# A change to a kernel

A Trainium2 kernel in raw Bass. Each change is traced through the code before it is run; then its result is given, and at the end why.

## The inputs

From the reference program:

~~~python
D_MODEL = 1024
BATCH = 1
SEQ = 1024
DEPTH = 1
DEC_BATCH = 8
DEC_SEQ = 16
PAST_LEN = 1024
CHUNK = 64
N_HEADS = 8
HEAD_DIM = 64
ATTN_W = N_HEADS * HEAD_DIM
N_IDX_HEADS = 8
IDX_DIM = 64
TOPK_MAX = 256
CONV_CH = 512
CONV_K = 31
FFN_HIDDEN = -(-8 * D_MODEL // (3 * 256)) * 256
NUM_BUCKETS = 32
MAX_DISTANCE = 128
Q_BLOCK = 128
EPS = 1e-6
NEG = -1e30
IN_SIZES = (ATTN_W, ATTN_W, ATTN_W, N_IDX_HEADS * IDX_DIM, IDX_DIM, N_IDX_HEADS, 2 * CONV_CH, D_MODEL, D_MODEL)
IN_COLS = 3 * ATTN_W + N_IDX_HEADS * IDX_DIM + IDX_DIM + N_IDX_HEADS + 2 * CONV_CH + 2 * D_MODEL
kernel_name = "hybrid_dsa_conformer_stream_step"
_drawn_inputs = setup_inputs
def setup_inputs(seed: int = 0) -> dict:
    key = jax.random.key(seed)
    ks = jax.random.split(key, 26)
    f32 = jnp.float32
    def nrm(k, shape, scale):
        return jax.random.normal(k, shape, f32) * scale
    def gain(k, shape):
        return 1.0 + 0.05 * jax.random.normal(k, shape, f32)
    return {
        "x_prompt": nrm(ks[0], (BATCH, SEQ, D_MODEL), 1.0),
        "x_sample": nrm(ks[1], (DEC_BATCH, DEC_SEQ, D_MODEL), 1.0),
        "cache_k": nrm(ks[2], (DEPTH, DEC_BATCH, PAST_LEN, N_HEADS, HEAD_DIM), 1.0),
        "cache_v": nrm(ks[3], (DEPTH, DEC_BATCH, PAST_LEN, N_HEADS, HEAD_DIM), 1.0),
        "cache_idx_k": nrm(ks[4], (DEPTH, DEC_BATCH, PAST_LEN, IDX_DIM), 1.0),
        "state_conv": nrm(ks[5], (DEPTH, DEC_BATCH, CONV_K - 1, CONV_CH), 0.5),
        "rel_bias": nrm(ks[6], (NUM_BUCKETS, N_HEADS), 0.5),
        "norm_mix_g": gain(ks[7], (DEPTH, D_MODEL)),
        "w_in": nrm(ks[8], (DEPTH, D_MODEL, IN_COLS), D_MODEL ** -0.5),
        "q_norm_g": gain(ks[9], (DEPTH, HEAD_DIM)),
        "k_norm_g": gain(ks[10], (DEPTH, HEAD_DIM)),
        "idx_k_norm_g": gain(ks[11], (DEPTH, IDX_DIM)),
        "conv_dw_w": nrm(ks[12], (DEPTH, CONV_K, 1, CONV_CH), CONV_K ** -0.5),
        "conv_dw_b": nrm(ks[13], (DEPTH, CONV_CH), 0.02),
        "conv_ln_g": gain(ks[14], (DEPTH, CONV_CH)),
        "conv_ln_b": nrm(ks[15], (DEPTH, CONV_CH), 0.02),
        "w_conv_out": nrm(ks[16], (DEPTH, CONV_CH, D_MODEL), CONV_CH ** -0.5),
        "w_attn_out": nrm(ks[17], (DEPTH, ATTN_W, D_MODEL), ATTN_W ** -0.5),
        "w_out": nrm(ks[18], (DEPTH, D_MODEL, D_MODEL), D_MODEL ** -0.5),
        "norm_ffn_g": gain(ks[19], (DEPTH, D_MODEL)),
        "w_ffn_gate": nrm(ks[20], (DEPTH, D_MODEL, FFN_HIDDEN), D_MODEL ** -0.5),
        "w_ffn_up": nrm(ks[21], (DEPTH, D_MODEL, FFN_HIDDEN), D_MODEL ** -0.5),
        "w_ffn_down": nrm(ks[22], (DEPTH, FFN_HIDDEN, D_MODEL), FFN_HIDDEN ** -0.5),
    }
def setup_inputs(seed=0):
    import zlib
    import numpy as np
    out = dict(_drawn_inputs(seed))
    spreads = {}
    factors = {'q_norm_g': 8.0, 'conv_dw_b': 4.082, 'conv_ln_g': 2.869, 'conv_ln_b': 7.909}
    for name, (base, spread) in spreads.items():
        noise = np.random.default_rng([zlib.crc32(name.encode()), seed]).standard_normal(out[name].shape)
        drawn = base * np.exp(spread * noise) if base else spread * noise
        out[name] = __import__('jax').numpy.asarray(drawn.astype(out[name].dtype))
    for name, factor in factors.items():
        out[name] = (out[name] * factor).astype(out[name].dtype)
    return out
~~~

## The kernel

This version passes the check below. Parts that the changes do not touch are left out, as marked.

~~~python
import math
from contextlib import ExitStack
import itertools
import numpy as np
import concourse.bass as bass
from concourse import mybir
F32 = mybir.dt.float32
F32R = mybir.dt.float32r
I32 = mybir.dt.int32
U16 = mybir.dt.uint16
U8 = mybir.dt.uint8
ALU = mybir.AluOpType
ACT = mybir.ActivationFunctionType
AX = mybir.AxisListType
P = 128
D = 1024
NP = 1024
NS, QS = 8, 16
PAST = 1024
NTOK = NP + NS * QS
NT = NTOK // P
PB = NP // P
G = 384
NG = NTOK // G
H, HD = 8, 64
HP = H // 2
AW = H * HD
CH = 512
CT = CH // P
CK = 31
HIST = CK - 1
FF = -(-8 * D // (3 * 256)) * 256
FT = FF // P
KD = D // P
# ... lines 35 to 39 left out
LS = PAST + NS * QS
# ... lines 41 to 44 left out
UP = HIST + NP
US = HIST + QS
NSEL = PB - 1
UW = UP + NS * US
SLAB = 53184
CONVO = 17088
# ... lines 51 to 76 left out
    def wait(self, but=0):
# ... lines 78 to 82 left out
def build(nc, A, O):
    with ExitStack() as ctx:
# ... lines 85 to 90 left out
        def take(n, off=None):
            if off is None:
                off = at[0]
                at[0] += n
            return place(n, off, F32)
# ... lines 96 to 101 left out
        def bank(b, n=512, w=1):
            return ps[:, 512 * b:512 * (b + w - 1) + n]
# ... lines 104 to 113 left out
        delta = take(QS)
# ... lines 115 to 119 left out
        iwS = small[:, 64:72]
# ... lines 121 to 138 left out
        hT = take(KD * NTOK).rearrange("p (t k c) -> p t k c", t=NT, k=KD)
# ... lines 140 to 144 left out
        scoreS = take(LS)
        uT = take(CT * UW).rearrange("p (j t) -> p j t", j=CT)
        o_w = at[0]
        iqT = take(HP * NTOK, o_q).rearrange("p (c t) -> p c t", c=HP)
        wiq = take(KD * IDXC, o_k).rearrange("p (k c) -> p k c", k=KD)
        xb = take(3 * D, o_w).rearrange("p (s d) -> p s d", s=3)
        hb = take(3 * D, o_w + 3 * D).rearrange("p (s d) -> p s d", s=3)
        o = o_w + 6 * D
        ikcT = take(4 * PAST, o_w + 8 * PAST).rearrange("p (s t) -> p s t", s=4)
        o += 6 * PAST
        ikT = take(NTOK, o)
        o += NTOK
        rl = take(2 * LS, o_w + CONVO + NTOK).rearrange("p (s t) -> p s t", s=2)
# ... lines 158 to 174 stand in the diff
        o = o_gmix + 3 * LS // 4
        thr = place(NSEL, o, I32)
        flip = place(NSEL, o + 8, I32)
        cnt = take(NSEL, o + 16)
        rest = take(NSEL, o + 24)
        kvec = take(2, o + 32)
        diff = take(2, o + 40)
        least = take(2, o + 48)
        assert NSEL <= 8 and o + 50 <= o_gmix + D
        signs = place(LS, o_gmix + LS // 2, U8)
        thrf = thr.bitcast(F32)
        hhi = take_r(KD * NTOK, o_w).rearrange("p (t k c) -> p t k c", t=NT, k=KD)
        hlo = take_r(KD * NTOK, o_h).rearrange("p (t k c) -> p t k c", t=NT, k=KD)
        wcol = take(4 * KD * P, o_k).rearrange("p (s k c) -> p s k c", s=4, k=KD)
        wcollo = take_r(4 * KD * P, o_k).rearrange("p (s k c) -> p s k c", s=4, k=KD)
        wcolhi = take_r(4 * KD * P, o_q).rearrange("p (s k c) -> p s k c", s=4, k=KD)
# ... lines 191 to 212 left out
        NLOG = (PB - 2) * H
# ... lines 214 to 244 left out
        NIQ, NIB = KD + 1, HP + 1
# ... lines 246 to 329 left out
        def S(name):
            if name not in s:
                s[name] = sem(name)
            return s[name]
        block = ctx.enter_context(nc.Block())
        def tok(t, n=P):
            return bass.ds(t * n, n)
# ... lines 337 to 339 left out
        before = {10: 0, 13: 1, 16: 2, 19: 3, 22: 4, 25: 5, 27: 6, 29: 7}
# ... lines 341 to 364 left out
        def step(i, kind):
# ... lines 366 to 374 left out
        NSIGN = 2
# ... lines 376 to 391 left out
            return 7 * (2 * c + m) + at + 1 if m < 2 else 14 * m + 2 * at + c + 1
        def activated(i, what, c):
            at = ("22", "11", "12", "21").index(what)
            return 4 * c + at + 1 if i == 0 else 8 * i + 2 * at + c + 1
        def multiplied(i, what, c):
# ... lines 397 to 402 stand in the diff
        @block.sync
        def _(sp):
            def const(dst, src):
                sp.dma_start(dst, src).then_inc(S("const_in"), 16)
            sp.dma_start(ident, A["ident"]).then_inc(S("first_in"), 16)
            sp.dma_start(gmix, A["norm_mix_g"].partition_broadcast(P)).then_inc(S("first_in"), 16)
            for j in range(3):
                sp.dma_start(xb[:, j], A["x"][tok(j), :]).then_inc(S(f"x_in{j}"), 16)
# ... lines 411 to 424 left out
                const(st[0:120, c], A["state"][120 * c:120 * c + 120, :])
            with sp.Fori(1, NG) as i:
                for j in range(3):
                    sp.wait_ge(S("h_made"), i * 3 + j - 2)
                    sp.dma_start(xb[:, j], A["x"][tok(i * 3 + j), :]).then_inc(S(f"x_in{j}"), 16)
# ... lines 430 to 437 stand in the diff
            sp.dma_start(A["iw_scr"], iwN[:, NT - 1]).then_inc(S("iw_out"), 16)
            sp.wait_ge(S("iw_out"), 16)
            for h in range(H):
# ... lines 441 to 460 stand in the diff
            for m in range(4, 12):
                sp.wait_ge(S("col_done"), NG * (m - 3))
                col_in(m // 4, m % 4)
            so = O["conv_sample"].rearrange("(s t) c -> s t c", s=NS)
            sp.dma_start(so[:, 0:HIST - QS], A["state"].rearrange("(s t) c -> s t c", s=NS)[:, QS:HIST])\
                .then_inc(S("out_state"), 16)
            sp.wait_ge(S("uo_made"), 2)
            sp.dma_start(so[:, HIST - QS:HIST], uo).then_inc(S("out_state"), 16)
            sp.dma_start(O["conv_prompt"], ut[0:HIST]).then_inc(S("out_state"), 16)
            for t in range(12, NCOL):
                sp.wait_ge(S("col_done"), NG * (t - 3))
                col_in(t // 4, t % 4)
                if t == NCOL - 4:
                    sp.wait_ge(S("mask_made"), 1)
                    sp.dma_start(A["mask_scr"], scoreS).then_inc(S("mask_out"), 16)
            sp.wait_ge(S("col_done"), NG * NCOL)
# ... lines 477 to 496 left out
            for h in range(H):
                r = slice(h * QS, (h + 1) * QS)
                sp.dma_start(biasS[r, PAST - P:PAST], skewed(h)[0:QS, 0:P]).then_inc(S("near_in"), 16)
# ... lines 500 to 516 left out
            def mask_in(st_):
                if st_ >= 2:
                    sp.wait_ge(S("biased"), unit_s[st_ - 2] + 1)
                sp.dma_start(maskS[st_ % 2], A["mask_scr"][st_ * QS:(st_ + 1) * QS].unsqueeze(0)
                             .to_broadcast([H, QS, LS])).then_inc(S(f"maskS_in{st_ % 2}"), 16)
# ... lines 522 to 591 left out
            def down_in(n):
# ... lines 593 to 599 left out
                sp.dma_start(fraw[n % 4], f_scr[ct][:, tok(g, G)]).then_inc(S(f"tile_in{n % 4}"), 16)
# ... lines 601 to 612 left out
            def y_out(g):
                for tt in range(3):
                    sp.wait_ge(S("y_made"), g * 6 + tt * 2 + 2)
                    sp.dma_start(O["y"][tok(g * 3 + tt), :], ys[:, tt]).then_inc(S(f"y_out{tt}"), 16)
# ... lines 617 to 622 left out
            for tt in range(3):
                for f in range(2):
                    r = slice(512 * f, 512 * f + 512)
                    sp.wait_ge(S("y_made"), (NG - 1) * 6 + tt * 2 + f + 1)
                    sp.dma_start(O["y"][tok((NG - 1) * 3 + tt), r], ys[:, tt, r]).then_inc(S(f"y_out{tt}"), 16)
            sp.wait_ge(S("ik_out"), 16)
# ... lines 629 to 633 left out
        def _(pe):
            mm = nc.tensor.matmul
# ... lines 636 to 640 left out
            def turn_h(i):
                for j in range(3):
                    pe.wait_ge(S("h_made"), i * 3 + j + 1)
                    if i:
                        pe.wait_ge(S("hT_made"), (i * 3 + j - 2) * 2)
                        pe.wait_ge(S("h_high"), x_high(i - 1, j))
# ... lines 647 to 650 left out
            def indexer(i):
                for p, c in enumerate(blocks):
                    if not (i == 0 and p < 2):
                        pe.wait_ge(S("iq_made"), i * NIB + p - 1)
                    if p == 0:
                        pe.wait_ge(S("h_split"), 3 * i + NIQ + 3 if i else 3 + 1)
                    dst = bank(6 + (i * NIB + p) % 2, G) if c < HP else bank(6 + (i * NIB + p) % 2, G)[0:72]
                    for k in range(KD):
                        if i == 0 and p == 1:
                            pe.wait_ge(S("h_split"), 3 + 1 + k + 1)
# ... lines 661 to 667 left out
                    if p == 1 and i + 1 == NG:
                        pe.wait_ge(S("iq_made"), i * NIB + 1)
                        pe.wait_ge(S("hT_made"), 2 * NT)
                        pe.wait_ge(S("h_high"), x_high(i, 2))
# ... lines 672 to 677 left out
            mm(bank(7, RN)[0:H], relb[0:NB], onehot[0:NB]).then_inc(S("bias_done"), 1)
# ... lines 679 to 682 left out
            for c in range(2):
                for j in range(CT):
                    l = nc.tensor.transpose(bank(c)[:, j * P:j * P + 120], st[0:120, c, j * P:(j + 1) * P],
                                            ident[0:120, 0:120])
            l.then_inc(S("state_turned"), 1)
            pe.wait_ge(S("iq_made"), NG * NIB)
            pe.wait_ge(S("ikn_made"), 2)
            for t in range(NT):
# ... lines 691 to 747 stand in the diff
            for j in range(CT):
                nc.tensor.transpose(bank(6)[:, j * P:(j + 1) * P], us[:, j], ident)
            for j in range(CT):
                l = nc.tensor.transpose(bank(7)[0:HIST, j * P:(j + 1) * P], uT[:, j, NP:NP + HIST], ident)
            l.then_inc(S("u_turned"), 1)
            for m in range(2, 4):
                columns(2, m)
            with pe.Fori(3, NCOL // 4) as i:
                for m in range(4):
                    columns(i, m)
            pe.wait_ge(S("col_evac"), NG * NCOL)
# ... lines 759 to 795 left out
            def layer_sums(k, c):
                if k == 0:
                    pe.wait_ge(S("conv_made"), CT)
                    if c:
                        pe.wait_ge(S("d_made"), CT * c)
                else:
# ... lines 802 to 804 left out
                    else:
                        pe.wait_ge(S("d_made"), CT * NG)
# ... lines 807 to 812 left out
            def logits(i, p):
                b, c = pairs[p]
                L = (b + 1) * P
# ... lines 816 to 997 left out
        def _(act):
# ... lines 999 to 1005 left out
            def turned_h(i):
                for j in range(3):
                    act.wait_ge(S("h_turned"), i * 3 + j + 1)
                    for c in range(2):
                        ac(hT[:, i * 3 + j:i * 3 + j + 1, 4 * c:4 * c + 4],
                           bank(2 * j + c).rearrange("p (o k t) -> p o k t", o=1, k=4), ACT.Copy).then_inc(S("hT_made"), 1)
                    if i >= 2:
                        act.wait_ge(S("iq_done"), (i - 1) * (HP + 1))
                    ac(xhi[i % 2][:, j], bank(2 * j, w=2).rearrange("p (k t) -> p k t", k=KD), ACT.Copy)\
                        .then_inc(S("h_high"), 1)
            def weights_high():
                act.wait_ge(S("wiq_in"), 64)
                ac(wikwhi, wikw, ACT.Copy).then_inc(S("h_high"), 1)
                for k in range(KD):
                    ac(wiqhi[:, k], wiq[:, k], ACT.Copy).then_inc(S("h_high"), 1)
# ... lines 1021 to 1023 left out
            for i in range(NG):
                if i + 1 < NG:
                    x_squares(i + 1)
                for p, c in enumerate(blocks):
                    act.wait_ge(S("iq_done"), i * NIB + p + 1)
# ... lines 1029 to 1032 left out
                    l.then_inc(S("iq_made"), 1)
                    if p == 1 and i + 1 < NG:
                        turned_h(i + 1)
                    if p == 1 and i + 1 == NG:
                        act.wait_ge(S("ik_turned"), 1)
                        ac(ikwN[:, 0:5], bank(2, 360).rearrange("p (t c) -> p t c", c=72), ACT.Copy)\
                            .then_inc(S("ikwN_made"), 1)
                        ac(ikwN[:, 5:9], bank(3, 288).rearrange("p (t c) -> p t c", c=72), ACT.Copy)\
                            .then_inc(S("ikwN_made"), 1)
            act.wait_ge(S("state_turned"), 1)
            for c in range(2):
                ac(uT[:, :, UP:].rearrange("p j (s t) -> p j s t", s=NS)[:, :, 4 * c:4 * c + 4, 0:HIST],
                   bank(c).rearrange("p (j t) -> p j t", j=CT)[:, :, 0:120].rearrange("p j (s t) -> p j s t", s=4),
                   ACT.Copy).then_inc(S("state_made"), 1)
            act.wait_ge(S("ik_turned"), 2)
# ... lines 1048 to 1085 stand in the diff
                    ac(signs[:, 0:L], sc, ACT.Sign, scale=-1.0, bias=thrf[:, n:n + 1], accum_out=cnt[:, n:n + 1])\
                        .then_inc(S("signs_made"), 1)
            def columns(t, glu):
                i, m = divmod(t, 4)
                e = m % 2
                if glu and t >= 2:
# ... lines 1092 to 1100 stand in the diff
                        l = ac(gb[:, e, tok(c, G)], bank(3 * (1 - e) + c, G), ACT.Sigmoid)
                    l.then_inc(S("col_evac"), 1)
                if not glu:
                    act.wait_ge(S("col_evac"), (t + 1) * NG)
                    act.dma_start(A["gate_scr"][bass.ds(t - NGLU, 1)].rearrange("o p t -> p (o t)"), gb[:, e])\
                        .then_inc(S(f"rows_out{e}"), 16)
            def qkv_high(f):
                act.wait_ge(S(f"wqkv_in{f % 2}"), 16 * (f // 2 + 1))
                ac(wqhi[f], wraw_[f], ACT.Copy).then_inc(S("qkv_high"), 1)
            for t in range(NCOL):
                columns(t, t < NGLU)
                if t == NGLU + 1:
                    act.wait_ge(S("u_turned"), 1)
                    ac(uo, bank(6), ACT.Copy).then_inc(S("uo_made"), 1)
                    ac(ut[0:HIST], bank(7)[0:HIST], ACT.Copy).then_inc(S("uo_made"), 1)
# ... lines 1116 to 1139 left out
            def turned(q):
                f, t = divmod(q, NT)
                act.wait_ge(S("qk_turned"), q + 1)
                if f < 2:
                    act.dma_start(O["k"][tok(t), HW * f:HW * f + HW], qn[:, q % 3]).then_inc(S(f"k_out{q % 3}"), 16)
                dst = (kT if f < 2 else qT)[:, 2 * (f % 2):2 * (f % 2) + 2, tok(t)]
                src = bank(4 + q % 3, HW).rearrange("p (c t) -> p c t", c=2)
                if f < 2:
                    ac(dst, src, ACT.Copy).then_inc(S("turn_made"), 1)
                else:
                    ac(dst, src, ACT.Copy, scale=qg).then_inc(S("turn_made"), 1)
            def values(t):
                act.wait_ge(S("qkv_done"), 5 * NT + t + 1)
                ac(vN[:, t, 0:HW], qkv_bank(4 * NT + t), ACT.Copy).then_inc(S("vN_low"), 1)
                ac(vN[:, t, HW:AW], qkv_bank(5 * NT + t), ACT.Copy).then_inc(S("vN_made"), 1)
                act.wait_ge(S("vN_low"), t + 1)
                act.wait_ge(S("vN_made"), t + 1)
                act.dma_start(O["v"][tok(t), :], vN[:, t]).then_inc(S(f"v_out{t % 3}"), 16)
            act.wait_ge(S("mask_made"), NSEL)
# ... lines 1159 to 1172 left out
            def layer_norm(k, c):
                if k == 0:
                    act.wait_ge(S("d_made"), CT * (c + 1))
                    if c >= 2:
                        act.wait_ge(S("sqsum_done"), c - 1)
                    ac(sqc[:, c % 2], cT[:, :, tok(c, G)], ACT.Square).then_inc(S("sq_made"), 1)
                else:
                    act.wait_ge(S("mask_out"), 16)
                    act.wait_ge(S("sqsum_done"), c + 1)
                    ac(std[:, tok(c, G)], bank(6, G), ACT.Copy).then_inc(S("std_made"), 1)
# ... lines 1183 to 1318 left out
            def first_product(m, c):
# ... lines 1320 to 1325 left out
                ac(p1t[c] if m % 2 else hidden_block(0, c, 0), bank(4 * c, TH), ACT.Copy).then_inc(S("p1_made"), 1)
# ... lines 1327 to 1361 left out
            for n in range(NG * FT):
# ... lines 1363 to 1369 left out
                ac(fhi[n % 4], fraw[n % 4], ACT.Copy).then_inc(S("w_high"), 1)
                ac(wdhi[n % 4], wdraw[n % 4], ACT.Copy).then_inc(S("w_high"), 1)
        @block.vector
        def _(dve):
            ve = nc.vector
            def low(lo, x, hi):
                return ve.tensor_tensor(lo, x, hi.bitcast(F32), ALU.subtract)
# ... lines 1377 to 1385 left out
            def x_low(i):
                for j in range(3):
                    dve.wait_ge(S("h_high"), x_high(i, j))
                    low(xlo[i % 2][:, j], hT[:, i * 3 + j], xhi[i % 2][:, j]).then_inc(S("h_split"), 1)
# ... lines 1390 to 1393 left out
            ve.tensor_scalar(brow[0:H], bank(7, RN)[0:H], bfar[0:H], None, ALU.subtract).then_inc(S("brow_made"), 1)
            dve.wait_ge(S("h_high"), 3 + 1)
            low(wikwlo, wikw, wikwhi).then_inc(S("h_split"), 1)
            for k in range(KD):
                dve.wait_ge(S("h_high"), 3 + 1 + k + 1)
                low(wiqlo[:, k], wiq[:, k], wiqhi[:, k]).then_inc(S("h_split"), 1)
# ... lines 1400 to 1403 left out
            ve.tensor_scalar(iwN, ikwN[:, :, HD:72], ISC, None, ALU.mult).then_inc(S("iw_made"), 1)
            ch.link(ve.tensor_tensor(ikn[:, :, 0:HD], ikwN[:, :, 0:HD], ikwN[:, :, 0:HD], ALU.mult))
            ve.tensor_reduce(ssq[:, 0:NT], ikn[:, :, 0:HD], AX.X, ALU.add).then_inc(S("ssik_made"), 1)
            dve.wait_ge(S("rik_made"), 1)
            ch.link(ve.tensor_tensor(ikwN[:, :, 0:HD], ikwN[:, :, 0:HD],
                                     rsq[:, 0:NT].unsqueeze(2).to_broadcast([P, NT, HD]), ALU.mult))
            for c in range(2):
                ve.tensor_tensor(ikn[:, :, 64 * c:64 * c + 64], ikwN[:, :, 0:HD],
                                 ikg.unsqueeze(1).to_broadcast([P, NT, HD]), ALU.mult).then_inc(S("ikn_made"), 1)
            dve.wait_ge(S("iq_done"), NG * NIB)
            ch.add(ve.memset(uT[:, :, 0:HIST], 0.0))
            n = 0
            dve.wait_ge(S("iw_made"), 1)
            for b in range(2, PB):
                L = (b + 1) * P
                if b == 4:
# ... lines 1420 to 1426 stand in the diff
                    w = iwN[:, b, h:h + 1]
                    if h == 0:
                        l = ve.tensor_scalar(score[b], rl[:, n % 2, 0:L], w, None, ALU.mult)
                    else:
# ... lines 1431 to 1440 stand in the diff
                        ch.wait(1)
                    ch.add(ve.tensor_scalar(hits[j % 2][:, 0:L], sc, thrf[:, n:n + 1], None, op, ALU.add,
                                            accum_out=cnt[:, n:n + 1]))
                ch.wait()
            tiles = list(enumerate(select))
# ... lines 1446 to 1452 stand in the diff
                count(ALU.is_ge, tiles[own])
                value = -1.0 if bit == 31 else float(1 << bit)
                ch.add(ve.tensor_scalar(flip[:, own], cnt[:, own], float(TOPK), value, ALU.is_lt, ALU.mult))
                dve.wait_ge(S("signs_made"), NSIGN * (32 - bit))
                ch.link(ve.tensor_tensor(diff, cnt[:, other], kvec, ALU.subtract))
                ch.link(ve.tensor_scalar(flip[:, other], diff, 0.0, value, ALU.is_gt, ALU.mult))
# ... lines 1459 to 1465 left out
            dve.wait_ge(S("u_made"), 2 * CT)
# ... lines 1467 to 1477 left out
            for i, n in enumerate([NSEL - 1] + list(range(NSEL - 1))):
                sc, L = select[n]
# ... lines 1480 to 1486 left out
                ve.scalar_tensor_tensor(sc, hit[:, 0:L], NEG, sc, ALU.mult, ALU.add).then_inc(S("mask_made"), 1)
            dve.wait_ge(S("u_turned"), 1)
            dve.wait_ge(S("u_made"), 2 * CT)
# ... lines 1490 to 1503 left out
            def qkv_low(f):
                dve.wait_ge(S("qkv_high"), f + 1)
                low(wqlo[f], wraw_[f], wqhi[f]).then_inc(S("qkv_split"), 1)
# ... lines 1507 to 1520 left out
            def less_mean(c):
                dve.wait_ge(S("csum_done"), c + 1)
                for j in range(CT):
                    ve.scalar_tensor_tensor(cT[:, j, tok(c, G)], bank(6, G), -1.0 / CH, cT[:, j, tok(c, G)],
                                            ALU.mult, ALU.add).then_inc(S("d_made"), 1)
            def over_std(j):
# ... lines 1527 to 1529 left out
                else:
                    ve.tensor_tensor(cT[:, j - NG], cT[:, j - NG], std, ALU.mult).then_inc(S("dn_made"), 1)
            def normalize(unit):
# ... lines 1533 to 1536 left out
                ve.tensor_scalar(p, p, rc[:, e:e + 1], None, ALU.mult).then_inc(S("p_made"), 1)
            def bias_max(dst, src, add, e, start):
                return ve.tensor_tensor_reduce(dst, src, add, -1.0, start, ALU.add, ALU.min, nmx[:, e:e + 1])
            def diagonal(st_):
# ... lines 1541 to 1545 left out
                for par in range(2):
                    r = slice(64 * par, 64 * par + 64)
                    t = slice(NP + st_ * QS, NP + (st_ + 1) * QS)
                    ve.tensor_copy(q[r, :, QS * par:QS * par + QS], qT[r, :, t]).then_inc(S("qbd_made"), 1)
            def biased(unit):
# ... lines 1551 to 1561 left out
                e, L = n % 4, (b + 1) * P
# ... lines 1563 to 1820 left out
            def down_low(n, f):
                dve.wait_ge(S("w_high"), NPROD * NMAT + 2 * n + 1 + f)
                lo, x, hi = ((flo, fraw, fhi), (wdlo, wdraw, wdhi))[f]
                low(lo[n % 4], x[n % 4], hi[n % 4]).then_inc(S("w_split"), 1)
# ... lines 1825 to 1873 left out
        def _(pool):
            gp = nc.gpsimd
# ... lines 1876 to 1882 left out
            def norm_group(i):
                for j in range(3):
                    pool.wait_ge(S("ss_made"), i * 3 + j + 1)
                    ch.link(gp.tensor_tensor(ms[:, j:j + 1], ss[:, j:j + 1], per_d, ALU.mult))
                    ch.link(gp.tensor_tensor(ms[:, j:j + 1], ms[:, j:j + 1], epsc, ALU.add))
                    gp.tensor_tensor(rstd[:, j:j + 1], ms[:, j:j + 1], mhalf[:, 0:1], ALU.pow)\
# ... lines 1889 to 1891 left out
                ch.loop(i - 1, 6)
                norm_group(i)
            ch.done(NG - 1)
            pool.wait_ge(S("const_in"), 16 * NCONST)
            ch.link(gp.tensor_scalar(qg, qg, HD ** -0.5, 0.0, ALU.mult, ALU.add))
# ... lines 1897 to 1915 stand in the diff
                if t < NGLU and t % 2:
                    j = t // 2
                    pool.wait_ge(S("col_evac"), NG * (t + 1))
                    a, b = (v.rearrange("p c t -> p (c t)") for v in (acopy, sigb))
                    gp.tensor_tensor(uT[:, j, HIST:UP], a[:, 0:NP], b[:, 0:NP], ALU.mult).then_inc(S("u_made"), 1)
                    gp.tensor_tensor(uSamp[:, j, :, HIST:US], a[:, NP:NTOK].rearrange("p (s q) -> p s q", s=NS),
                                     b[:, NP:NTOK].rearrange("p (s q) -> p s q", s=NS), ALU.mult)\
                        .then_inc(S("u_made"), 1)
                if t == NGLU - 1:
                    pool.wait_ge(S("u_made"), 2 * CT)
# ... lines 1926 to 1928 left out
            def inverse_norm(q):
# ... lines 1930 to 1934 left out
                gp.tensor_tensor(rsq[:, r], msq[:, r], mhalf[:, 0:4], ALU.pow).then_inc(S("rsq_made"), 1)
            def gain(q):
# ... lines 1937 to 1941 left out
                gp.tensor_tensor(qn[:, q % 3], raw[:, q % 3], kg[:, HW * f:HW * f + HW],
                                 ALU.mult).then_inc(S("qn_made"), 1)
# ... lines 1944 to 1949 left out
            pool.wait_ge(S("near_in"), 16 * 3 * H)
            for i in range(len(steps)):
                if step(i, "prompt") is not None:
                    for n in (2 * step(i, "prompt"), 2 * step(i, "prompt") + 1):
# ... lines 1954 to 1956 left out
                        if b < 2:
                            ch.link(gp.tensor_copy(nb[n % 2], near[:, h]))
                            gp.memset(nb[n % 2][0:CHUNK, 2 * P - CHUNK:2 * P], NEG).then_inc(S("nb_made"), 1)
# ... lines 1960 to 1963 left out
                if step(i + 2, "sample") is not None:
                    st_ = step(i + 2, "sample")
                    pool.wait_ge(S(f"maskS_in{st_ % 2}"), 16 * (st_ // 2 + 1))
                    gp.tensor_tensor(maskS[st_ % 2], maskS[st_ % 2], biasS, ALU.add).then_inc(S("maskS_made"), 1)
# ... lines 1968 to 1978 left out
            def hidden_product(i, c, which):
# ... lines 1980 to 1985 left out
                gp.tensor_tensor(b, b, x, ALU.mult).then_inc(S("fp_made"), 1)
# ... lines 1987 to 1990 left out
def layouts(i):
# ... lines 1992 to 1999 left out
    out = {
        "x": cat(i["x_prompt"][0], i["x_sample"].reshape(-1, D)),
        "ident": np.eye(P, dtype=np.float32),
        "delta": con(np.tile(np.eye(QS, dtype=np.float32), (H, 1))),
# ... lines 2004 to 2038 left out
    A = {k[3:]: nc.dram_tensor(k, v.shape, mybir.dt.from_np(v.dtype), kind="ExternalInput").ap()
         for k, v in arrays.items()}
# ... lines 2041 to 2050 left out
~~~

## The check

Each version is built for the chip and then run in the instruction-level simulator with its race detector on. The run must end, and the outputs must be finite and agree with the reference within bounds. A version can fail by a data race, a semaphore race, a deadlock, NaN or inf, wrong values, a read of memory that it has not written, or a refusal by the build. The simulator fills memory that was never written with NaN and refuses most reads of bytes that still belong to an earlier tile.

## Change 1, to the kernel above

~~~diff
--- before.py
+++ after.py
@@ -158,17 +158,21 @@
         ikwN = take(NT * 72, o_w + 3 * LS).rearrange("p (t c) -> p t c", t=NT)
         ikn = take(NT * P, o_w + 3 * LS + NT * 72).rearrange("p (t c) -> p t c", t=NT)
         assert 3 * LS + NT * 72 + NT * P <= 6 * D
-        iqS = take(H * P, o).rearrange("p (s h q) -> p s h q", s=NS, h=H)
+        iqS = take(H * P // 2, o).rearrange("p (r h q) -> p r h q", r=NS // 2, h=H)
+        iqSh = take(H * P // 2, o + H * P // 2).rearrange("p (h r q) -> p r h q", r=NS // 2, h=H)
         o += H * P
         o_wikw = o
         wikw = take(KD * 72, o).rearrange("p (k c) -> p k c", k=KD)
         o += KD * 72
-        SW = take(NS * P, o).rearrange("p (s t) -> p s t", s=NS)
+        SW = take(NS * 2 * QS, o).rearrange("p (s t) -> p s t", s=NS)
         o += NS * P
+        o_st = o
         st = take(2 * CH, o).rearrange("p (s c) -> p s c", s=2)
         o += 2 * CH
         ikwT = take(NTOK, o)
+        rlN = take(NS * P, o).rearrange("p (s t) -> p s t", s=NS)
         o += NTOK
+        rlS = [uT[:, j, HIST:UP] for j in range(CT)] + [take(PAST, o_w + PAST * j) for j in range(3)] + [take(PAST, o_st)]
         hits = [place(LS, o_gmix + LS // 4 * e, U8) for e in range(2)]
         hit = hits[0]
         upto = place(LS, o_gmix + LS // 4, U16)
@@ -397,6 +401,22 @@
             return 8 * i + 2 * ("22", "11", "12", "21").index(what) + c + 1
         NTERM = {1: 0, 5: 1, 6: 2, 4: 3, 7: 4, 2: 0, 3: 0}
         WTERM = {1: 0, 5: 1, 6: 2, 7: 3, 3: 4, 2: 0, 4: 0}
+        sampled = {2: (0,), 3: (1,), 4: (2, 3), 5: (4,), 6: (5, 6), 7: (7, 8)}
+        NMAX = 6
+        def relus_done(u):
+            return u + 1 + max(u + 1 - NMAX, 0)
+        def maxes_done(u):
+            return min(u + 1, NMAX)
+        NSU = NS + 1
+        CORDER = (1, 2, 0)
+        def score_bank(b, p, e):
+            return bank(2 * (p % 2) + e) if b < 4 else bank(2 * (2 * (p % 2) + e), w=2)
+        def sample_terms(u, e):
+            if u == NS:
+                return rlN[:, 4 * e:4 * e + 4].rearrange("p s t -> p (s t)")
+            return rlS[4 * e + u // 2][:, 512 * (u % 2):512 * (u % 2) + 512]
+        def sample_bank(u, e):
+            return bank(4 + 2 * (u % 2) + e)
         def x_high(i, j):
             return j + 1 if i == 0 else 3 * i + NIQ + j + 1
         NXH = 3 * NG + NIQ
@@ -430,8 +450,16 @@
             sp.wait_ge(S("brow_made"), 1)
             sp.dma_start(A["bias_scr"], brow[0:H].unsqueeze(1).to_broadcast([H, P, RN])).then_inc(S("bias_out"), 16)
             sp.wait_ge(S("iq_done"), 2 * (HP + 1))
-            for st_ in range(4):
-                sp.dma_start(ikcT[0:HD, st_], A["cache_ik"][st_]).then_inc(S(f"ikc_in{st_}"), 16)
+            for st_ in range(NS):
+                e, r = divmod(st_, NS // 2)
+                sp.dma_start(ikcT[64 * e:64 * e + 64, r], A["cache_ik"][st_]).then_inc(S("ikc_in"), 16)
+            for c in range(HP):
+                sp.wait_ge(S("iq_made"), 2 * NIB + c + 2)
+                for h in range(2):
+                    for e in range(2):
+                        sp.dma_start(iqSh[64 * e:64 * e + 64, :, 2 * c + h],
+                                     iqT[64 * h:64 * h + 64, c, NP + 64 * e:NP + 64 * e + 64]
+                                     .rearrange("p (r q) -> p r q", q=QS)).then_inc(S("iqs_in"), 16)
             sp.wait_ge(S("ikn_made"), 2)
             sp.dma_start(O["ik"].rearrange("(t p) d -> p t d", p=P), ikn[:, :, 0:HD]).then_inc(S("ik_out"), 16)
             sp.wait_ge(S("iw_made"), 1)
@@ -441,20 +469,13 @@
                 sp.dma_start(iwS[h * QS:(h + 1) * QS, :],
                              A["iw_scr"].rearrange("(s q) h -> h q s", q=QS)[h],
                              allow_slow_non_contiguous=True).then_inc(S("iws_in"), 16)
-            sp.wait_ge(S("iq_made"), NG * (HP + 1))
-            for h in range(H):
-                sp.dma_start(iqS[0:HD, :, h], iqT[64 * (h % 2):64 * (h % 2) + 64, h // 2, NP:NTOK]
-                             .rearrange("p (s q) -> p s q", s=NS)).then_inc(S("iqs_in"), 16)
             sp.wait_ge(S("iq_done"), NG * (HP + 1))
             def col_in(i, m):
                 sp.dma_start(wcol[:, m], A["w_cols"][bass.ds(i * 4 + m, 1)].rearrange("o p k c -> p (o k) c"))\
                     .then_inc(S(f"tile_in{m}"), 16)
             for m in range(4):
                 col_in(0, m)
-            for st_ in range(4, NS):
-                sp.wait_ge(S("logit_done"), NLOG + st_ - 3)
-                sp.dma_start(ikcT[0:HD, st_ - 4], A["cache_ik"][st_]).then_inc(S(f"ikc_in{st_ - 4}"), 16)
-            sp.wait_ge(S("heads_summed"), NS)
+            sp.wait_ge(S("heads_summed"), 1)
             def qkv_in(f):
                 sp.dma_start(wraw_[f], A["w_qkv"][f // 2][:, :, HW * (f % 2):HW * (f % 2) + HW]).then_inc(S(f"wqkv_in{f % 2}"), 16)
             qkv_in(0)
@@ -691,57 +712,70 @@
                 l = nc.tensor.transpose(bank(2, w=3)[:, t * P:(t + 1) * P], ikn[:, t], ident)
             l.then_inc(S("ik_turned"), 1)
             pe.wait_ge(S("ikT_made"), 3)
-            n = 0
-            for b in range(2, PB):
+            def sample_logits(u):
+                if u == 0:
+                    pe.wait_ge(S("iqs_made"), 1)
+                    pe.wait_ge(S("ikc_in"), 16 * NS)
+                if u >= 2:
+                    pe.wait_ge(S("sample_relu"), relus_done(u - 2))
+                    pe.wait_ge(S("sample_max"), maxes_done(u - 2))
+                if u < NS:
+                    r, k0 = u // 2, 512 * (u % 2)
+                    for e in range(2):
+                        h = slice(64 * e, 64 * e + 64)
+                        mm(sample_bank(u, e), iqS[h, r], ikcT[h, r, k0:k0 + 512]).then_inc(S("sample_done"), 1)
+                else:
+                    for r in range(NS // 2):
+                        for e in range(2):
+                            h = slice(64 * e, 64 * e + 64)
+                            l = mm(sample_bank(u, e)[:, r * P:(r + 1) * P], iqS[h, r], ikT[h, NP:NTOK])
+                            if r == NS // 2 - 1:
+                                l.then_inc(S("sample_done"), 1)
+            for p in range(NLOG // 2):
+                b, c = 2 + p // HP, p % HP
                 L = (b + 1) * P
-                for c in range(HP):
-                    if n >= 4:
-                        pe.wait_ge(S("relu_done"), n - 2)
-                    for o0 in range(0, L, 512):
-                        w = min(512, L - o0)
-                        for e in range(2):
-                            r = slice(64 * e, 64 * e + 64)
-                            l = mm(bank(2 * ((n + e) % 4), w=2)[:, o0:o0 + w], iqT[r, c, tok(b)], ikT[r, o0:o0 + w])
-                            if o0 + w == L:
-                                l.then_inc(S("logit_done"), 1)
-                    n += 2
-            pe.wait_ge(S("relu_done"), n)
-            pe.wait_ge(S("iqs_in"), 16 * H)
+                if p >= 2:
+                    pe.wait_ge(S("relu_done"), 2 * p if b == 4 and c == 0 else 2 * p - 2)
+                if b == 4 and c == 1:
+                    pe.wait_ge(S("sample_relu"), relus_done(NS))
+                    pe.wait_ge(S("sample_max"), maxes_done(NS))
+                for o0 in range(0, L, 512):
+                    w = min(512, L - o0)
+                    for e in range(2):
+                        r = slice(64 * e, 64 * e + 64)
+                        l = mm(score_bank(b, p, e)[:, o0:o0 + w], iqT[r, c, tok(b)], ikT[r, o0:o0 + w])
+                        if o0 + w == L:
+                            l.then_inc(S("logit_done"), 1)
+                for u in sampled.get(p, ()):
+                    sample_logits(u)
+            pe.wait_ge(S("relu_done"), NLOG - 2)
             pe.wait_ge(S("sw_made"), NS)
-            def sum_heads(st_):
-                pe.wait_ge(S("relu_done"), n + st_ + 1)
-                for o0, w in ((0, 512), (512, 512), (1024, 128)):
-                    l = mm(bank(5, w=3)[:, o0:o0 + w], SW[:, st_], rl[:, st_ % 2, o0:o0 + w],
-                           start=st_ == 0, stop=st_ == NS - 1)
-                l.then_inc(S("heads_summed"), 1)
-            for st_ in range(NS):
-                pe.wait_ge(S(f"ikc_in{st_ % 4}"), 16 * (st_ // 4 + 1))
-                if st_:
-                    pe.wait_ge(S("relu_done"), n + st_)
-                q = iqS[0:HD, st_]
-                for o0 in (0, 512):
-                    mm(bank(2, w=3)[:, o0:o0 + 512], q, ikcT[0:HD, st_ % 4, o0:o0 + 512])
-                mm(bank(4, P), q, ikT[0:HD, NP:NTOK]).then_inc(S("logit_done"), 1)
-                if st_:
-                    sum_heads(st_ - 1)
-            sum_heads(NS - 1)
-            pe.wait_ge(S("scoreS_copied"), 1)
+            for o0, w in ((0, 512), (512, 512), (PAST, P)):
+                for r in range(2):
+                    for g in range(NS // 2):
+                        st_ = 2 * g + r
+                        terms = rlS[st_][:, o0:o0 + w] if o0 < PAST else rlN[:, st_]
+                        l = mm(bank(0, w=3)[32 * g:32 * g + 32, o0:o0 + w], SW[:, st_], terms, start=r == 0, stop=r == 1)
+            l.then_inc(S("heads_summed"), 1)
             pe.wait_ge(S("state_made"), 2)
+            pe.wait_ge(S("relu_done"), NLOG)
             def columns(i, m, first=False):
                 t = i * 4 + m
                 pe.wait_ge(S("col_split"), t + 1)
-                for c in range(NG):
-                    if first and m < 2:
-                        pe.wait_ge(S("h_split"), NXH + c + 1)
+                for j, c in enumerate(CORDER):
+                    if first and m == 0:
+                        pe.wait_ge(S("h_split"), NXH + j + 1)
+                    elif first and m == 1:
+                        pe.wait_ge(S("scoreS_copied"), 1)
                     else:
-                        pe.wait_ge(S("col_evac"), (t - 2) * NG + c + 1)
+                        pe.wait_ge(S("col_evac"), (t - 2) * NG + j + 1)
                     for k in range(KD):
                         l = mm3(bank(3 * (1 - m % 2) + c, G).rearrange("p (t c) -> p t c", c=P),
                                 wcolhi[:, m, k], wcollo[:, m, k],
                                 hhi[:, 3 * c:3 * c + 3, k], hlo[:, 3 * c:3 * c + 3, k], k == 0, k == KD - 1)
                     l.then_inc(S("col_done"), 1)
             for t in range(NGLU):
-                columns(t // 4, t % 4, t < 4)
+                columns(t // 4, t % 4, t < 2)
             for m in range(2):
                 columns(2, m)
             pe.wait_ge(S("us_made"), 1)
@@ -1048,38 +1082,44 @@
             for c in range(3):
                 w = min(512, NTOK - 512 * c)
                 ac(ikT[:, 512 * c:512 * c + w], bank(2 + c, w), ACT.Copy).then_inc(S("ikT_made"), 1)
-            n = 0
             act.wait_ge(S("bias_out"), 16)
-            for b in range(2, PB):
-                for h in range(H):
-                    act.wait_ge(S("logit_done"), n + 1)
-                    if n >= 2:
-                        act.wait_ge(S("term_added"), n - 1)
-                    ac(rl[:, n % 2, 0:(b + 1) * P], bank(2 * (n % 4), w=2)[:, 0:(b + 1) * P], ACT.Relu)\
-                        .then_inc(S("relu_done"), 1)
-                    n += 1
+            for n in range(NLOG):
+                p, e = divmod(n, 2)
+                b = 2 + p // HP
+                act.wait_ge(S("logit_done"), n + 1)
+                if n >= 2:
+                    act.wait_ge(S("term_added"), n - 1)
+                ac(rl[:, n % 2, 0:(b + 1) * P], score_bank(b, p, e)[:, 0:(b + 1) * P], ACT.Relu)\
+                    .then_inc(S("relu_done"), 1)
+                for u in sampled.get(p, ()) if e else ():
+                    act.wait_ge(S("sample_done"), 2 * u + 1)
+                    ac(sample_terms(u, 0), sample_bank(u, 0), ACT.Relu).then_inc(S("sample_relu"), 1)
+                    if u >= NMAX:
+                        act.wait_ge(S("sample_done"), 2 * u + 2)
+                        ac(sample_terms(u, 1), sample_bank(u, 1), ACT.Relu).then_inc(S("sample_relu"), 1)
+                if n == 3:
+                    act.wait_ge(S("ik_out"), 16)
+                    ac(hhi[:, 3:6], hT[:, 3:6], ACT.Copy).then_inc(S("h_high"), 1)
+                if n >= 2 * NS and n % 5 == 0 and n < 2 * NS + 15:
+                    k = 6 + (n - 2 * NS) // 5
+                    ac(hhi[:, k:k + 1], hT[:, k:k + 1], ACT.Copy).then_inc(S("h_high"), 1)
             def col_high(i, m):
                 act.wait_ge(S(f"tile_in{m}"), i * 16 + 16)
                 ac(wcolhi[:, m], wcol[:, m], ACT.Copy).then_inc(S("col_high"), 1)
-            act.wait_ge(S("term_added"), n)
-            act.wait_ge(S("iqs_in"), 16 * H)
+            act.wait_ge(S("iqs_in"), 16 * 2 * H)
             for m in range(3):
                 col_high(0, m)
-            for st_ in range(NS):
-                act.wait_ge(S("logit_done"), n + st_ + 1)
-                if st_ >= 2:
-                    act.wait_ge(S("heads_summed"), st_ - 1)
-                ac(rl[:, st_ % 2], bank(2, w=3, n=128), ACT.Relu).then_inc(S("relu_done"), 1)
-                c = st_ - (NS - NG)
-                if c >= 0:
-                    ac(hhi[:, 3 * c:3 * c + 3], hT[:, 3 * c:3 * c + 3], ACT.Copy).then_inc(S("h_high"), 1)
-            act.wait_ge(S("heads_summed"), NS)
-            ac(scoreS, bank(5, w=3, n=P), ACT.Copy).then_inc(S("scoreS_copied"), 1)
+            act.wait_ge(S("heads_summed"), 1)
+            ac(scoreS, bank(0, w=3, n=P), ACT.Copy).then_inc(S("scoreS_copied"), 1)
+            for k in range(3):
+                ac(hhi[:, k:k + 1], hT[:, k:k + 1], ACT.Copy).then_inc(S("h_high"), 1)
             def sign_step(g):
                 step = g - g // 6
                 if g % 6 == 5 or step >= 32:
                     return
                 act.wait_ge(S("thr_made"), step + 1)
+                if step == 0:
+                    act.wait_ge(S("score_done"), NSEL)
                 for j, (n, (sc, L)) in enumerate(signed):
                     if step or j:
                         act.wait_ge(S("signs_made"), NSIGN * step + j)
@@ -1092,9 +1132,9 @@
                     act.wait_ge(S("u_made"), 2 * (t // 2))
                 if not glu and t >= NGLU + 2:
                     act.wait_ge(S(f"rows_out{e}"), (i * 2 + m // 2 - NGLU // 2) * 16)
-                for c in range(NG):
-                    sign_step(t * NG + c)
-                    act.wait_ge(S("col_done"), t * NG + c + 1)
+                for j, c in enumerate(CORDER):
+                    sign_step(t * NG + j)
+                    act.wait_ge(S("col_done"), t * NG + j + 1)
                     if glu:
                         l = ac((acopy if e else sigb)[:, c], bank(3 * (1 - e) + c, G), ACT.Copy if e else ACT.Sigmoid)
                     else:
@@ -1420,7 +1460,7 @@
                     dve.wait_ge(S("iws_in"), 16 * H)
                     ch.wait()
                     for st_ in range(NS):
-                        ve.tensor_scalar(SW[:, st_, st_ * QS:(st_ + 1) * QS], delta, iwS[:, st_:st_ + 1], None, ALU.mult)\
+                        ve.tensor_scalar(SW[:, st_, QS * (st_ % 2):QS * (st_ % 2) + QS], delta, iwS[:, st_:st_ + 1], None, ALU.mult)\
                             .then_inc(S("sw_made"), 1)
                 for h in range(H):
                     dve.wait_ge(S("relu_done"), n + 1)
@@ -1431,10 +1471,20 @@
                         dve.wait_ge(S("term_added"), n)
                         l = ve.scalar_tensor_tensor(score[b], rl[:, n % 2, 0:L], w, score[b], ALU.mult, ALU.add)
                     l.then_inc(S("term_added"), 1)
+                    if n == 0:
+                        dve.wait_ge(S("state_turned"), 1)
+                    if n == 11:
+                        dve.wait_ge(S("h_high"), NXH + 1)
+                        low(hlo[:, 3:6], hT[:, 3:6], hhi[:, 3:6]).then_inc(S("h_split"), 1)
+                    for u in sampled.get(n // 2, ()) if n % 2 else ():
+                        if u >= NMAX:
+                            continue
+                        dve.wait_ge(S("sample_done"), 2 * u + 2)
+                        ve.tensor_scalar(sample_terms(u, 1), sample_bank(u, 1), 0.0, None, ALU.max)\
+                            .then_inc(S("sample_max"), 1)
                     n += 1
-            for c in range(NG):
-                dve.wait_ge(S("h_high"), NXH + c + 1)
-                low(hlo[:, 3 * c:3 * c + 3], hT[:, 3 * c:3 * c + 3], hhi[:, 3 * c:3 * c + 3]).then_inc(S("h_split"), 1)
+            dve.wait_ge(S("h_high"), NXH + 4)
+            low(hlo[:, 6:9], hT[:, 6:9], hhi[:, 6:9]).then_inc(S("h_split"), 1)
             def count(op, tiles):
                 for j, (n, (sc, L)) in enumerate(tiles):
                     if j >= 2:
@@ -1446,7 +1496,7 @@
             own, other = slice(0, NSEL - NSIGN), slice(NSEL - NSIGN, NSEL)
             for j, (n, (sc, L)) in enumerate(signed):
                 ch.add(ve.memset(kvec[:, j:j + 1], float(L - 2 * TOPK)))
-            dve.wait_ge(S("score_done"), NSEL)
+            dve.wait_ge(S("score_done"), NSEL - NSIGN)
             ve.memset(thr, 0).then_inc(S("thr_made"), 1)
             dve.wait_ge(S("thr_made"), 1)
             for bit in range(31, -1, -1):
@@ -1897,19 +1947,28 @@
             pool.wait_ge(S("ssik_made"), 1)
             ch.link(gp.tensor_scalar(msq[:, 0:NT], ssq[:, 0:NT], 1.0 / HD, EPS, ALU.mult, ALU.add))
             gp.tensor_tensor(rsq[:, 0:NT], msq[:, 0:NT], mhalf[:, 0:NT], ALU.pow).then_inc(S("rik_made"), 1)
+            def low(lo, x, hi):
+                return gp.tensor_tensor(lo, x, hi.bitcast(F32), ALU.subtract)
+            pool.wait_ge(S("iqs_in"), 16 * 2 * H)
+            gp.tensor_copy(iqS, iqSh).then_inc(S("iqs_made"), 1)
             for b in range(2, PB):
                 L = (b + 1) * P
                 pool.wait_ge(S("term_added"), H * (b - 1))
                 gp.memset(score[b][0:CHUNK, L - CHUNK:L], NEG).then_inc(S("score_done"), 1)
-            def low(lo, x, hi):
-                return gp.tensor_tensor(lo, x, hi.bitcast(F32), ALU.subtract)
             def col_low(t):
                 pool.wait_ge(S("col_high"), t + 1)
-                low(wcollo[:, t % 4], wcol[:, t % 4], wcolhi[:, t % 4]).then_inc(S("col_split"), 1)
-            for m in range(3):
-                col_low(m)
+                for k in range(0, KD, 2):
+                    l = low(wcollo[:, t % 4, k:k + 2], wcol[:, t % 4, k:k + 2], wcolhi[:, t % 4, k:k + 2])
+                l.then_inc(S("col_split"), 1)
+            col_low(0)
             pool.wait_ge(S("scoreS_copied"), 1)
             gp.tensor_tensor(scoreS[:, PAST:LS], scoreS[:, PAST:LS], newneg, ALU.add).then_inc(S("score_done"), 1)
+            for k in range(3):
+                pool.wait_ge(S("h_high"), NXH + 5 + k)
+                l = low(hlo[:, k:k + 1], hT[:, k:k + 1], hhi[:, k:k + 1])
+            l.then_inc(S("h_split"), 1)
+            for m in range(1, 3):
+                col_low(m)
             pool.wait_ge(S("state_made"), 2)
             for t in range(NCOL - 3):
                 col_low(t + 3)
~~~

### Trace

1. The hunks, in diff order.
 - Layout: `iqS` is halved and `iqSh` added. `SW` shrinks to 32 columns per sample. `rlN` is placed over `ikwT`, and `rlS` over `uT`, `o_w` and `o_st`.
 - Helpers: `sampled`, `relus_done`, `maxes_done`, `CORDER`, `score_bank`, `sample_bank`.
 - SP: all eight caches go into the two partition halves of `ikcT`, four in each, on `ikc_in`. There are 16 DMAs into `iqSh`. The ring refills are removed, and `heads_summed` becomes 1.
 - PE: sample logits are interleaved in banks 4-7, heads are summed into banks 0-2, and columns follow `CORDER`.
 - ACT: interleaved relus, and `hhi` copied in pieces on `h_high`.
 - DVE: `SW` slices, `sample_max`, two `hlo` pieces on `h_split`, and `score_done` at `NSEL - NSIGN`.
 - Pool: the `iqS` copy, split `col_low`, and the last `hlo` piece on `h_split`.

2. Offsets from `o_w`: `ikcT` 8192..12288, `ikT` 12288..13440, `iqS`/`iqSh` 13440..14464, `SW` 15040..15296, `st` 16064..17088, `ikwT` 17088..18240, `rlN` 17088..18112, `rl` from 18240. `rlS[4..6]` cover 0..3072 and `rlS[7]` covers `st`. Does `rlS[7]` destroy `st` early? Only u=6 and u=7 write it, both on ACT, which already waited `state_turned`. `rlN` is written at u=8 by ACT, after its `ik_turned` wait. `rlS[0..3]` are `uT[:, j, HIST:UP]`, disjoint from the state columns and the memset. Pool's product overwrites them only after `col_evac`, which ACT raises after `heads_summed`. These overlays are ordered.

3. Query gather: 4·2·2 = 16 DMAs raise `iqs_in` to 256 = `16 * 2 * H`. The flat (h, r, q) layout is viewed as r, h, q, so `[:, 2c+h]` is [64, 4, 16], matching the source. Pool copies it into `iqS`, and PE waits `iqs_made`. The order of `blocks` is left out. The caches total 8·16 = 128 on `ikc_in`, which u=0 waits for in full.

4. PSUM, first trips. p=0 uses banks 0, 1 and p=1 banks 2, 3. p=2 waits `relu_done` 2, which frees banks 0, 1. u=0 uses banks 4, 5 and u=1 banks 6, 7. u=2 waits `sample_relu` 1 and `sample_max` 1. u=8 waits `relus_done(6)` = 8 and 6 maxes; ACT's count after u=6 is 6+2 = 8.
 Middle: p=8 takes banks 0-3 after `relu_done` 16. p=9 takes banks 4-7 after 12 relus and 6 maxes, the full totals.
 Last: p=22 uses banks 0-3 and p=23 banks 4-7. The head sum in banks 0-2 waits 46 = NLOG-2, so p=22 has been read. Columns m=0 use banks 3-5 after `relu_done` 48, and m=1 uses banks 0-2 after `scoreS_copied`. No bank is reused early.

5. Head sum: sample 2g+r lands on rows 32g+16r+q = 16·sample+q, which is the layout of `scoreS`. Could the `start` of one g clear another's partial sums? The Trainium skill's PSUM page states that on trn2 the clear covers the bank times the 32-partition quadrants written. Each g owns one quadrant and only r=0 starts, so nothing is lost. The zeroing of the other half of `SW` is in left-out lines. Terms come from `sample_terms(u, e)` = `rlS[4*e + u//2]`, agreeing with `divmod(st_, 4)`.

6. `hhi` pieces. Tiles 3-5 cover 3072..6144, over `ikwN` and `ikn`; ACT waits `ik_out`. The copies at n=20, 25, 30 give k=6, 7, 8. k=8 covers 8192..9216, which is `ikcT` row 0, read by u=0 and u=1. By n=9 ACT has waited `sample_done` 5, so both are finished. Tiles 0-2 are written after `heads_summed`, when `rlS[4..6]` are dead. `wcolhi` over `iqT` follows `logit_done` 48 and all of `iqs_in`. These close.

7. Deadlock? ACT at n=3 waits for `ik_out`, for which SP needs only `iq_made` and `ikn_made`. DVE at n=11 waits `h_high` NXH+1, raised at n=3. Pool's `iqs_in` depends only on SP. No cycle shows.

8. `score_done` at 5: Pool raises it for b=2..6 first, then b=7, then `scoreS`. DVE's own tiles are the first five, if `select` is in that order, which is left out. ACT waits for all 7 before signing.

9. `h_split` now has two incrementing engines. DVE raises NXH+1 at n=11, and after its loop does `low(hlo[:, 6:9], ...)` with another increment. Pool does `low(hlo[:, k:k + 1], ...)` for k=0..2 with one increment. PE waits `h_split` at NXH+1, NXH+2, NXH+3 for c = 1, 2, 0. Can Pool's increment arrive before DVE's second?

10. Pool's waits before that increment: `term_added` up to 48, `col_high` 1, `scoreS_copied`, and `h_high` NXH+5..7. The 48th `term_added` belongs to the last accumulate in DVE's loop, which precedes the second `low`. `col_high`, `scoreS_copied` and `h_high` come from ACT. In this stretch ACT waits for `term_added` at most 46, `iqs_in`, tile DMAs and `heads_summed`. PE raises `heads_summed` after `relu_done` 46 and `sw_made` 8, with the sample terms done; none names the second `low`. ACT's first `thr_made` wait, in `columns`, comes after its last `hhi` copy. No chain therefore puts DVE's second increment before Pool's.

11. Consequence: the first increment is safe, because `term_added` 48 follows n=11 on DVE. The value NXH+2 can be met either by DVE's piece or by Pool's. If Pool's came first, PE would run c=2 on `hlo[:, 6:9]` before it is written. By duration Pool is likely later: it has a split `col_low`, the `scoreS` add and three two-input lows, against one long DVE low. Likely timing is not an order, and the wait stays ambiguous. The earlier kernel had every one of these increments on DVE.

12. The `col_low` and `hlo` pieces signal only on Pool's last instruction. Each piece is elementwise on the same partitions, and the GPSIMD page of the Trainium skill has each core start the next instruction after its own share, with completion needing all cores. The last signal covers the earlier pieces.

13. Overlays, banks, counts and the quadrant sums hold in the printed lines. What remains is the wait on `h_split` at NXH+2, which increments from two unordered engines can satisfy. That holds on every schedule as a missing order, whatever the values turn out to be. The forecast is that the race detector reports a semaphore race there; a data race on `hlo[:, 6:9]` would only follow from it.

Verdict before the run: it fails with a semaphore race (chance of passing: 14 in 100).

### Result

The version failed with a semaphore race.

~~~text
SemaphoreRace: Pool (I-19887) increments semaphore 181:h_split from 20 to 21 and is not ordered after PE (I-1912)'s wait for it >= 20, which can be met by DVE (I-15928) (incremented it to 20) and also by this update: on hardware the wait may pass after either.
~~~

## Trying a fix

Steps 9 to 11 found this. PE's wait `h_split` >= 20 is NXH+2, with NXH = 18; DVE's second increment gives 20, Pool's gives 21. The repair is to order Pool's increment after DVE's second; one Pool wait at NXH+2 does so.

~~~diff
--- before.py
+++ after.py
@@ -1964,4 +1964,5 @@
             pool.wait_ge(S("scoreS_copied"), 1)
             gp.tensor_tensor(scoreS[:, PAST:LS], scoreS[:, PAST:LS], newneg, ALU.add).then_inc(S("score_done"), 1)
+            pool.wait_ge(S("h_split"), NXH + 2)
             for k in range(3):
                 pool.wait_ge(S("h_high"), NXH + 5 + k)
~~~

Pool's increment now follows both increments that PE's wait for 20 counts, so it cannot meet that wait. DVE's second piece needs only its finished loop and `h_high` 22, which ACT reaches at n=30, so the new wait closes no cycle. Counts and space stay unchanged. The remaining risk is a second fault hidden behind this one, in overlays or `select` order that rest on left-out lines. Chance of passing: 77 in 100.

The patched version passed the check.

The run confirms that ordering Pool's increment after both of DVE's clears the report and uncovers no other fault in the simulator; a chip did not run it. The patch cures the fault and keeps the change. It gives up the overlap of Pool's three `hlo` pieces with DVE's second `low`. Only the last piece raises `h_split`, so a wait just before that piece would also do, untested.

## Why change 1 failed

The deciding rule is that an increment which a wait did not count, and by which the wait could also be met, is safe only when it is ordered after the wait or after the increments that the wait counted. The message supports it. Before the change DVE raised all three increments in its own order, which protected these lines. By the code a chip could be harmed: PE could read `hlo[:, 6:9]` before DVE wrote it. How often that order occurs is not known.

The trace in hindsight. The forecast was right. Steps 9 and 10 decided it, and their conclusions hold.

Step 7 is false twice. "SP needs only `iq_made` and `ikn_made`": SP also passes `brow_made` and `iq_done` 2·(HP+1) = 10 in the printed lines. "Pool's `iqs_in` depends only on SP": SP waits on ACT's `iq_made` before each group of four gathers. Neither makes a cycle. Step 10's lists of waits are incomplete: Pool also waits for `iqs_in`, and ACT at the last scores also waits for `logit_done`, and earlier for `sample_done` and `ik_out`. None of these follows DVE's second `low`, so the step's conclusion stands.

Step 5 (zeroed halves of `SW`), step 8 (order of `select`) and step 3 (`blocks`) rest on left-out lines. Step 11's view that Pool is likely later is a guess. The patched version's pass, with those lines unchanged, bears the left-out lines out for the simulator only; it says nothing of that guess.

To carry over. When part of a job moves to another engine but keeps incrementing the same semaphore, list every increment by engine. For each intermediate wait value, check that any increment the wait does not count is ordered after the wait or after the increments it does count.
